# A change to a kernel

A Trainium2 kernel in Tile. Each change is traced through the code before it is run; then its result is given, and at the end why.

## The inputs

From the reference program:

~~~python
D_MODEL = 2048
BATCH = 1
SEQ = 256
DEPTH = 1
N_MEM = 256
N_MIXERS = 2
EXPAND = 2
INNER = EXPAND * D_MODEL
XA_HEADS = 4
XA_WIDTH = INNER // 4
XA_DIM = XA_WIDTH // XA_HEADS
MIX_WIDTH = INNER - XA_WIDTH
DN_HEAD_DIM = 128
DN_V_HEADS = MIX_WIDTH // DN_HEAD_DIM
DN_QK_HEADS = DN_V_HEADS // 2
DN_QK_WIDTH = DN_QK_HEADS * DN_HEAD_DIM
DN_CONV = 4
DN_CHUNK = 64
DN_MIX_COLS = 2 * DN_QK_WIDTH + MIX_WIDTH + 2 * DN_V_HEADS
DN_PROJ = DN_MIX_COLS + XA_WIDTH + INNER
SB_HEAD_DIM = 128
SB_HEADS = MIX_WIDTH // SB_HEAD_DIM
SB_BLOCK = 128
SB_MIX_COLS = 3 * MIX_WIDTH
SB_PROJ = SB_MIX_COLS + XA_WIDTH + INNER
EPS = 1e-6
D_MIX = D_MODEL
D_POOL = D_MIX // 2
POOL_WINDOWS = (2, 4, 8, 16)
N_POOL_GROUPS = len(POOL_WINDOWS)
POOL_GROUP = D_POOL // N_POOL_GROUPS
D_ATTN = D_MIX - D_POOL
N_HEADS = 8
HEAD_DIM = D_ATTN // N_HEADS
IDX_HEADS = 16
IDX_DIM = 64
INDEXER_SCALE = (IDX_HEADS * IDX_DIM) ** -0.5
MAX_TOPK = 256
Q_BLOCK = 128
N_BUCKETS = 32
MAX_DISTANCE = 128
def setup_inputs(seed=0):
    out = dict(first_inputs(seed))
    for name, value in second_inputs(seed + 1).items():
        if name != "x":
            out[name + "_2"] = value
    return out
def setup_inputs(seed=0):
    import zlib
    import numpy as np
    out = dict(_drawn_inputs(seed))
    spreads = {}
    factors = {'mem_norm_g': 8.0,
     'xa_q_norm_g': 8.0,
     'xa_k_norm_g': 8.0,
     'dn_out_norm_g': 3.756,
     'ln2_b_2': 2.79}
    for name, (base, spread) in spreads.items():
        noise = np.random.default_rng([zlib.crc32(name.encode()), seed]).standard_normal(out[name].shape)
        drawn = base * np.exp(spread * noise) if base else spread * noise
        out[name] = __import__('jax').numpy.asarray(drawn.astype(out[name].dtype))
    for name, factor in factors.items():
        out[name] = (out[name] * factor).astype(out[name].dtype)
    return out
~~~

## The kernel

This version passes the check below. Parts that the changes do not touch are left out, as marked.

~~~python
import math
from contextlib import ExitStack
import numpy as np
import concourse.bass as bass
import concourse.tile as tile
from concourse import mybir
from concourse._compat import with_exitstack
F32 = mybir.dt.float32
F32R = mybir.dt.float32r
BF16 = mybir.dt.bfloat16
U32 = mybir.dt.uint32
I32 = mybir.dt.int32
AF = mybir.ActivationFunctionType
OP = mybir.AluOpType
AX = mybir.AxisListType
PSUM = bass.MemoryType.PSUM
DRAM = bass.MemoryType.DRAM
D = 2048
T = 256
KT = D // 128
# ... lines 21 to 31 left out
class Stream:
# ... lines 33 to 56 left out
    def _split(self):
        if self.ns < len(self.src):
            while self.nl < min(self.ns + len(self._slots(self.raw_slots, self.ns)), len(self.src)):
# ... lines 60 to 63 left out
            h = pool.tile([128, 1024], F32R, name="wh" + name)
            l = pool.tile([128, 1024], F32R, name="wl" + name)
            for sl in self._pieces(self.ns):
                self.act.activation(out=h[:, sl], in_=r[:, sl], func=AF.Copy)
                self.dve.follow("A")
# ... lines 69 to 71 left out
    def prime(self, n):
        while self.nl < n:
            self._load()
    def ahead(self):
        while self.ns < min(self.ng + len(self._slots(self.split_slots, self.ns)), len(self.src)):
            self._split()
    def next(self, ahead=True):
        if ahead:
            self.ahead()
        while self.ns <= self.ng:
            self._split()
        p = self.parts.pop(self.ng)
        self.ng += 1
        return p
# ... lines 86 to 104 left out
def tile_blocks(ctx, tc, P, out, dbg=None, stop=None):
# ... lines 106 to 108 left out
    act = Paced(nc.scalar, "A", clk, lambda op, kw: 0.05 if op == "dma_start" else 0.22 + 0.75e-3 * _free(kw["out"]))
    dve = Paced(nc.vector, "V", clk, lambda op, kw: 0.16 + 1.04e-3 * max(
        _free(kw[n]) for n in ("out", "in_", "in_values") if n in kw))
    pool = Paced(nc.gpsimd, "G", clk, lambda op, kw: 1.0 if op == "dma_start" else 0.2 + 2.2e-3 * _free(kw["out"]))
# ... lines 113 to 115 left out
    def copy_act(out, in_):
        act.activation(out=out, in_=in_, func=AF.Copy)
    def tt(out, a, b, op):
        dve.tensor_tensor(out=out, in0=a, in1=b, op=op)
    def ts(out, a, s1, s2=None, op0=OP.mult, op1=OP.add):
        if s2 is None:
# ... lines 122 to 124 left out
    def stt(out, a, s, b, op0, op1, accum=None):
        if accum is None:
# ... lines 127 to 131 left out
    wpool = ctx.enter_context(tc.tile_pool(name="w", bufs=1))
# ... lines 133 to 138 left out
    def _take(side):
        s = free.pop(0)
        t = psp.tile([128, 512], F32, name=f"bank{s}")
        held[id(t)] = (s, side, t)
        side_held[0] += side
        return t
    def put(*ts_):
        for t in ts_:
            s, side, _ = held.pop(id(t))
            side_held[0] -= side
            free.append(s)
    def get(n=1):
        while side_held[0] + n > cap[0] or len(free) < n:
# ... lines 152 to 154 left out
    def bank():
        n = 0
        while not free:
            pump()
            n += 1
            assert n < 1000
        return _take(0)
# ... lines 162 to 167 left out
    ws = Stream(nc, act, dve, wpool, granules, 3, 3)
# ... lines 169 to 172 left out
    def rsqrt_dve(y, z, wk):
        ts(wk.bitcast(U32), z.bitcast(U32), 1, None, op0=OP.logical_shift_right)
        ts(y.bitcast(I32), wk.bitcast(I32), -1.0, float(0x5F3759DF))
        for _ in range(3):
            tt(wk, z, y, OP.mult)
            stt(wk, wk, -0.5, y, OP.mult, OP.mult)
            stt(y, wk, 1.5, y, OP.add, OP.mult)
    def rsqrt_act(y, z, wk):
# ... lines 181 to 184 left out
        stt(y, wk, 1.5, y, OP.add, OP.mult)
    sides = []
    mark = [0.0]
    def pump(n=1):
        for _ in range(n):
            if clk["P"] == mark[0]:
                clk["P"] += 0.4
            mark[0] = clk["P"]
            for g in list(sides):
                try:
                    next(g)
                except StopIteration:
                    sides.remove(g)
    def after(us):
        t = clk["P"] + us
        while clk["P"] < t:
            yield
    def on(engines="", lat=0.3):
        t = max([clk["P"]] + [clk[e] for e in engines]) + lat
        while clk["P"] < t:
            yield
    def spare(e, us):
        while clk[e] > clk["P"] + us:
# ... lines 208 to 210 left out
    def drain(g=None):
        while (g in sides) if g is not None else sides:
            pump()
    def later(done, c, m, pt):
        yield from on()
        keep = done(c, m, pt)
        if hasattr(keep, "send"):
            keep = yield from keep
        if not keep:
            put(pt)
    def wstat(n, xh, xl, nk, done, side=1, pre=None):
        for c0 in range(0, n, 2):
            m = min(2, n - c0)
            pt = bank()
            for c in range(m):
                for g in range(nk // 8):
                    wh, wl = (t.rearrange("p (k e) -> p k e", e=128) for t in ws.next())
                    for k in range(8):
                        kk = g * 8 + k
                        if pre is not None and c0 + c == 0:
                            pre(kk)
                        for i, (a, b) in enumerate(((wh, xh), (wh, xl), (wl, xh))):
                            pe.matmul(out=pt[:, c * 256:(c + 1) * 256], lhsT=a[:, k, :], rhs=b[:, kk, :],
                                      start=(kk == 0 and i == 0), stop=(kk == nk - 1 and i == 2))
# ... lines 235 to 240 stand in the diff
            for kk in range(nk):
                wh, wl = ws.next()
                if pre is not None and c == 0:
                    pre(kk)
                for e in range(8):
                    o = pts[e // 2][:, e % 2 * 256:e % 2 * 256 + 256]
                    for i, (a, b) in enumerate(((wh, xh), (wh, xl), (wl, xh))):
                        pe.matmul(out=o, lhsT=a[:, e * 128:e * 128 + 128], rhs=b[:, kk, :],
                                  start=(kk == 0 and i == 0 and e % 2 == 0),
                                  stop=(kk == nk - 1 and i == 2 and e % 2 == 1))
                    if e % 2 == 1:
                        pump()
            for e in range(4):
                sides.append(later(done, c * 8 + e * 2, 2, pts[e]))
    def xstat(n, xh, xl, nk, done, side=1, pre=None, hold=0):
        def mm(pt, m, kk, wh, wl, k):
            sl = slice(m * 128, m * 128 + 128)
            for i, (a, b) in enumerate(((xh, wh), (xh, wl), (xl, wh))):
                pe.matmul(out=pt, lhsT=a[:, kk, sl], rhs=b[:, k, :],
                          start=(kk == 0 and i == 0), stop=(kk == nk - 1 and i == 2))
        for c in range(n):
            pts = [bank(), bank()]
            late = []
            for g in range(nk // 2):
                held_back = c == n - 1 and g >= nk // 2 - hold
                wh, wl = (t.rearrange("p (k e) -> p k e", e=512) for t in ws.next(not held_back))
                for k in range(2):
                    kk = g * 2 + k
                    if pre is not None and c == 0:
                        pre(kk)
                    mm(pts[0], 0, kk, wh, wl, k)
                    if held_back:
                        late.append((kk, wh, wl, k))
                    else:
                        mm(pts[1], 1, kk, wh, wl, k)
                    pump(side)
            if late:
                sides.append(later(done, c, 0, pts[0]))
                for j, x in enumerate(late):
                    mm(pts[1], 1, *x)
                    pump(side)
                    if j == 2:
                        ws._split()
                sides.append(later(done, c, 1, pts[1]))
            else:
                for m in range(2):
                    sides.append(later(done, c, m, pts[m]))
    def xwide(n, xh, xl, nk, done, pre=None):
        for c in range(n):
            pts = [[bank() for _ in range(2)] for _ in range(2)]
            for kk in range(nk):
                wh, wl = ws.next()
                if pre is not None and c == 0:
                    pre(kk)
                for e in range(2):
                    for i, (a, b) in enumerate(((xh, wh), (xl, wh), (xh, wl))):
                        for m in range(2):
                            pe.matmul(out=pts[m][e], lhsT=a[:, kk, m * 128:m * 128 + 128], rhs=b[:, e * 512:e * 512 + 512],
                                      start=(kk == 0 and i == 0), stop=(kk == nk - 1 and i == 2))
                        if i % 2 or e:
                            pump()
            for e in range(2):
                for m in range(2):
                    sides.append(later(done, 2 * c + e, m, pts[m][e]))
# ... lines 305 to 312 stand in the diff
    b1 = ExitStack()
    ctx.callback(b1.close)
    p1 = b1.enter_context(tc.tile_pool(name="p1", bufs=1))
    tri = p1.tile([128, 128], F32, name="tri")
    pool.memset(tri, 1.0)
# ... lines 318 to 324 left out
    gcols = p1.tile([128, 2 * KT + 5], F32, name="gcols")
    act.dma_start(out=gcols, in_=P["gcols"])
    og = gcols[:, 2 * KT:2 * KT + 1]
    copy_act(ones, ones)
    gqk = p1.tile([128, 2], F32, name="gqk")
    tt(gqk, gcols[:, 2 * KT + 1:2 * KT + 3], gcols[:, 2 * KT + 3:2 * KT + 5], OP.mult)
    pk = ExitStack()
    kvp = pk.enter_context(tc.tile_pool(name="kvp", bufs=1, side="right"))
    mh = kvp.tile([128, KT, T], F32R, name="mh")
    ml = kvp.tile([128, KT, T], F32R, name="ml")
    mraw, xraw = y_t[:, :KT, :], y_t[:, KT:, :]
    for a in range(4):
        nc.sync.dma_start(out=mraw[:, a:a + 1, :], in_=P["memT"][:, a:a + 1, :])
        ws.prime(a + 1)
# ... lines 339 to 342 left out
    def split_mem(k):
        if k % 2 and k + 3 < KT:
            act.dma_start(out=mraw[:, k + 3:k + 5, :], in_=P["memT"][:, k + 3:k + 5, :])
        if k < KT:
            g = gcols[:, KT + k:KT + k + 1]
            ident_act(mh[:, k, :], mraw[:, k, :], scale=g)
            dve.follow("A")
            stt(ml[:, k, :], mraw[:, k, :], g, mh[:, k, :].bitcast(F32), OP.mult, OP.subtract)
    state = {"xexp": 0, "gates": False, "kv": 0, "rsm": False, "h": 0, "prep": 0, "done": 0, "inv": 0, "merged": 0, "kvm": False, "ssx": 0, "xa": 0, "evac": 0}
    MT0, MT = 8, 2
    def prep_h():
# ... lines 354 to 359 left out
        for k in range(0, KT, 4):
# ... lines 361 to 363 left out
        for m in range(2):
            for c in range(4):
                sl = mtok[m][:, c * 512:c * 512 + 512]
                act.activation(out=sl, in_=sl, func=AF.Square, accum_out=ssm[:, m, c:c + 1])
                yield from spare("A", 2)
        yield from on("A")
# ... lines 370 to 374 left out
        for k in range(0, KT, 4):
            act.activation(out=sq[k > 0], in_=xraw[:, k:k + 4, :], func=AF.Square)
            yield from on("A")
            if k:
                tt(sq[0], sq[0], sq[1], OP.add)
                yield from on("V")
        for w in (2, 1):
            tt(sq[0][:, :w, :], sq[0][:, :w, :], sq[0][:, w:2 * w, :], OP.add)
        yield from on("V", 2.5)
# ... lines 384 to 390 left out
        put(ps)
        rsqrt_dve(rx, zz, wkx)
        for k in range(KT):
            yield from spare("V", 3)
            stt(xraw[:, k, :], xraw[:, k, :], gcols[:, k:k + 1], rx, OP.mult, OP.mult)
            yield from on("V")
            copy_act(hh[:, k, :], xraw[:, k, :])
            dve.follow("A")
            tt(hl[:, k, :], xraw[:, k, :], hh[:, k, :].bitcast(F32), OP.subtract)
            state["h"] = k + 1
    sides.append(prep_h())
# ... lines 402 to 404 left out
    def kv_done(c, m, pt):
        while not state["rsm"]:
            yield
        yield from on("V")
        dst = ktok if c < 2 else vtok
        ident_act(dst[:, m, (c % 2) * 512:(c % 2) * 512 + 512], pt, scale=rsm[:, m:m + 1])
        if c == 1 and m == 1:
            sides.append(k_norm())
        state["kv"] += 1
    def k_norm():
        kTm.append(kvp.tile([128, 8, T], F32, name="kTm"))
# ... lines 416 to 419 left out
        yield from on("A")
        for m in range(2):
            for h in range(XH):
                act.activation(out=sqj, in_=ktok[:, m, h * 256:h * 256 + 256], func=AF.Square,
                               accum_out=ssk[:, m, h:h + 1])
                yield from spare("A", 2)
        yield from on("A")
# ... lines 427 to 429 left out
        for m in range(2):
            for h in range(XH):
                ts(ktok[:, m, h * 256:h * 256 + 256], ktok[:, m, h * 256:h * 256 + 256], rk[:, m, h:h + 1])
            yield from on("V")
        for c in range(0, 8, 2):
# ... lines 435 to 440 left out
            copy_act(kTm[0][:, c:c + 2, :].rearrange("p a t -> p (a t)"), ps)
            put(ps)
        state["kvm"] = True
    split_mem(0)
    ws._split()
    split_mem(1)
    xwide(2, mh, ml, KT, kv_done, pre=lambda k: split_mem(k + 2))
# ... lines 448 to 457 left out
    def gates(abT):
        yield from on("A")
# ... lines 460 to 465 left out
        tt(g["w0"], v[:, :NV, :], bc(adt[:, 1, :, None], [128, NV, 2]), OP.add)
        ts(g["w2"], v[:, NV:, :], -1.0, 80.0, op0=OP.mult, op1=OP.min)
        put(ps)
# ... lines 469 to 473 left out
        yield from on("A")
        ts(g["w2"], g["w2"], 1.0, None, op0=OP.add)
        dve.reciprocal(out=g["beta"], in_=g["w2"])
        stt(g["w0"], g["w0"], 0.0, g["w1"], OP.max, OP.add)
        stt(g["g"], g["w0"], -1.0, bc(adt[:, 0, :, None], [128, NV, 2]), OP.mult, OP.mult)
        yield from on("V")
# ... lines 480 to 487 left out
        yield from on("V")
# ... lines 489 to 492 left out
        copy_act(gct, ps[:48, 128:256])
        put(ps)
# ... lines 495 to 498 left out
    def ab_done(c0, m, pt):
        abT = kvp.tile([48, T], F32, name="abT")
        copy_act(abT, pt[:48, :T])
        sides.append(gates(abT))
    def xq_ss(h, sq):
        yield from on("A")
# ... lines 505 to 511 left out
        put(ps)
        state["ssx"] += 1
    def xq_done(c0, m, pt):
        sq = p1.tile([128, 2, T], F32, name="xsq", bufs=2)
        act.activation(out=sq, in_=pt.rearrange("p (c t) -> p c t", c=2), func=AF.Square)
        for c in range(2):
            ident_act(xqT[:, c0 + c, :], pt[:, c * T:(c + 1) * T], scale=gqk[:, c:c + 1])
        sides.append(xq_ss(c0 // 2, sq))
    xdone = set()
    def zx_done(c0, m, pt):
        while state["xexp"] < XH:
            yield
        yv = y_t[:, 24 + c0:26 + c0, :]
        pv = pt.rearrange("p (c t) -> p c t", c=2)
        if c0 in xdone:
            z = p1.tile([128, 2, T], F32, name="xsq", bufs=2)
            act.activation(out=z, in_=pv, func=AF.Silu)
            tt(yv, yv, z, OP.mult)
        else:
            act.activation(out=yv, in_=pv, func=AF.Silu)
        xdone.add(c0)
    rqx = p1.tile([128, 2, XH], F32, name="rqx")
    zqx = p1.tile([128, 2, XH], F32, name="zqx")
    def cross_scale():
        while state["ssx"] < XH or not state["kvm"] or state["kv"] < 8:
            yield
        yield from on("AV")
# ... lines 539 to 542 left out
    def cross(lane):
        for h in range(lane, XH, 4):
            while "rq" not in state:
# ... lines 546 to 558 left out
            yield from on("V")
# ... lines 560 to 562 left out
            yield from on("A")
# ... lines 564 to 566 left out
            yield from on("V")
# ... lines 568 to 573 left out
            copy_act(pT, ps.rearrange("p (m t) -> p m t", m=2))
            state["xexp"] += 1
            yield from on("A")
# ... lines 577 to 582 left out
            pv = ps.rearrange("p (c t) -> p c t", c=2)
            if 2 * h in xdone:
                tt(yv, yv, pv, OP.mult)
            else:
                copy_act(yv, pv)
            xdone.add(2 * h)
            put(ps)
    def need_h(k):
        while state["h"] <= k:
            pump()
    wide(1, hh, hl, KT, lambda c, m, pt: xq_done(c, m, pt), pre=need_h)
    xqT = kvp.tile([128, 8, T], F32, name="xqT")
    sides += [cross_scale()] + [cross(n) for n in range(XH)]
    wstat(1, hh, hl, KT, ab_done)
    for n in FILL["x"]:
        wstat(2, hh, hl, KT, lambda c0, m, pt, n=n: zx_done(2 * (n - NQK), 2, pt))
# ... lines 599 to 605 left out
    dnp = dn_stack.enter_context(tc.tile_pool(name="dnp", bufs=1, side="right"))
# ... lines 607 to 612 left out
    def conv(pt, ch, acc):
        for c in range(2):
            ident_act(acc[:, c, :], pt[:, c * T:(c + 1) * T], scale=taps[:, ch[c], 3:4])
        yield from on("A")
# ... lines 617 to 646 left out
    def z_done(i, pt):
# ... lines 648 to 650 left out
        pv = pt.rearrange("p (c t) -> p c t", c=2)
# ... lines 652 to 654 left out
        elif i in odone:
# ... lines 656 to 662 left out
        while i not in odone:
# ... lines 664 to 676 left out
    def preps():
        while not state["gates"]:
            yield
        nxt = gate_rows(0)
        for i in range(NQK):
# ... lines 682 to 684 left out
            while state["evac"] <= i or (i >= NQK - EARLY and NQK - 1 - i not in ydone):
# ... lines 686 to 688 left out
            pa, pv, pk_ = yield from get(3)
# ... lines 690 to 693 left out
            for v in range(2):
                for t in range(2):
                    pe.transpose(out=pv[:, (2 * v + t) * 128:(2 * v + t + 1) * 128],
                                 in_=vf[:, v, t * 128:t * 128 + 128], identity=ident)
            pe.transpose(out=pk_[:, :128], in_=h[0][:, 1, :], identity=ident)
            yield from on("A")
# ... lines 700 to 706 left out
            yield from on("V")
            ts(sm["zk"], sm["zk"], EPS, None, op0=OP.add)
# ... lines 709 to 717 left out
            copy_act(kt, pk_[:, :128])
# ... lines 719 to 724 left out
            pv4 = pv.rearrange("p (v t d) -> p v t d", v=2, t=2)
            vt4 = vt.rearrange("p (v t) d -> p v t d", t=2)
            yield from on("V")
            ts(sm["eq"], sm["eq"], 128.0 * EPS * EPS, None, op0=OP.add)
            for t in range(2):
                ident_act(vt4[:, :, t, :], pv4[:, :, t, :], scale=sm["sk"][:, t:t + 1])
            put(pv, pk_)
            yield from on("AV")
# ... lines 733 to 739 left out
            put(pa)
# ... lines 741 to 749 left out
    def inverts():
        for gi in range(NQK // GRP):
            while state["prep"] < (gi + 1) * GRP:
# ... lines 753 to 758 left out
            yield from on("G", 2.5)
            for j in range(31):
# ... lines 761 to 766 left out
                yield from spare("G", 2)
            yield
            while state["done"] < (gi - 1) * GRP:
# ... lines 770 to 776 left out
            yield from on("G", XD)
            for b in range(3):
                sl = slice(32 * b, 32 * b + 32)
                c0 = (0, 32, 0)[b]
                dve.transpose(out=XTg[sl, :, c0:c0 + 32], in_=Xg[sl, :, sl])
            yield from on("V")
            state["inv"] = gi + 1
    def merges():
        for gi in range(NQK // GRP):
            while state["inv"] <= gi:
# ... lines 787 to 789 left out
    def recurs():
        for gi in range(NQK // GRP):
            while state["merged"] <= gi:
# ... lines 793 to 795 left out
    def merge(gi):
# ... lines 797 to 807 left out
        for b in (32, 96):
            copy_act(Cb[b:b + 32, :, :32], pc[b:b + 32])
        yield from on("A")
# ... lines 811 to 820 left out
        put(psC)
        yield from on("AV")
        C2 = dnp.tile([128, M, 64], F32, name="Cb")
        for half in range(M // 8):
# ... lines 825 to 831 left out
            copy_act(C2[64:128, half * 8:half * 8 + 8, :], p2[64:128])
            yield from on("A")
# ... lines 834 to 839 left out
            put(ps)
        yield from on("A")
    def pair(gi, pr):
# ... lines 843 to 856 left out
        copy_act(u0, p4)
        for a in range(2):
            tt(u0d[:, a], u0[:, a], bc(hs[a]["ds"], [128, 2, 128]), OP.mult)
        yield from on("AV")
# ... lines 861 to 863 left out
        copy_act(S, p4)
        put(ps)
        yield from on("A")
# ... lines 867 to 872 left out
        for a in range(2):
            for v in range(2):
                h = 2 * (i0 + a) + v
                stt(hs[a]["vt"][:, 2 * v + 1, :], pks[0][:, a * 256 + v * 128:a * 256 + v * 128 + 128], gsm["nE"][:, h, 1:2],
                    hs[a]["vt"][:, 2 * v + 1, :], OP.mult, OP.add)
                ident_act(tq[:, a, v, :], pks[1][:, a * 256 + v * 128:a * 256 + v * 128 + 128], scale=gsm["E"][:, h, 1:2])
        put(*pks)
        yield from on("AV")
# ... lines 881 to 887 left out
        copy_act(u1, p4)
        put(ps)
        yield from on("A")
# ... lines 891 to 904 left out
        for a in range(2):
            pv = [p.rearrange("p (a v d) -> p a v d", a=2, v=2)[:, a] for p in po]
            ov = o[a].rearrange("p (v t) d -> p v t d", t=2)
            copy_act(ov[:, :, 0, :], pv[0])
            tt(ov[:, :, 1, :], pv[1], tq[:, a], OP.add)
        put(*po)
        yield from on("V")
# ... lines 912 to 914 left out
        yield from on("AV")
        for a in range(2):
            stt(sso[:, a].rearrange("p (v t) -> p v t", t=2), sso[:, a].rearrange("p (v t) -> p v t", t=2), 1.0 / 128,
                bc(hs[a]["eq"][:, None, :], [128, 2, 2]), OP.mult, OP.add)
        rsqrt_dve(rso, sso, wko)
        yield from on("V")
# ... lines 921 to 923 left out
        yield from on("AV")
        for a in range(2):
# ... lines 926 to 931 left out
            odone.add(i)
            put(ps)
            state["done"] = i + 1
# ... lines 935 to 940 left out
    sides += [recurs(), merges(), preps(), inverts()]
    for i in range(NQK):
        while state["done"] <= i - NB:
            pump()
        wstat(4, hh, hl, KT, head_done(i))
        for h in FILL.get(i, ()):
            while EARLY <= h < NQK and state["done"] <= min(h, NQK - 6):
                pump()
            wstat(2, hh, hl, KT, lambda c0, m, pt, h=h: z_done(h, pt))
    def split_y(k, n):
        copy_act(n[0], y_t[:, KO[k], :])
        dve.follow("A")
        tt(n[1], y_t[:, KO[k], :], n[0].bitcast(F32), OP.subtract)
    pts = [[bank(), bank()] for _ in range(2)]
    def out_mm(c, k0, k1, yh, yl, pre=None):
        for k in range(k0, k1, 2):
            wh, wl = (t.rearrange("p (k e) -> p k e", e=512) for t in ws.next())
            for kk in range(2):
                if pre is not None:
                    pre(k + kk)
                for m in range(2):
                    sl = slice(m * 128, m * 128 + 128)
                    for i, (a, b) in enumerate(((yh, wh), (yh, wl), (yl, wh))):
                        pe.matmul(out=pts[c % 2][m], lhsT=a[:, k - k0 + kk, sl], rhs=b[:, kk, :],
                                  start=(k + kk == 0 and i == 0), stop=(k + kk == 31 and i == 2))
                pump()
    for k in range(2):
        split_y(k, (hh[:, k, :], hl[:, k, :]))
    out_mm(0, 0, 16, hh, hl, pre=lambda k: k < 14 and split_y(k + 2, (hh[:, k + 2, :], hl[:, k + 2, :])))
    out_mm(1, 0, 16, hh, hl)
# ... lines 971 to 978 left out
    p2 = p2s.enter_context(tc.tile_pool(name="p2", bufs=1, side="right"))
    x1s = ExitStack()
    ctx.callback(x1s.close)
    x1p = x1s.enter_context(tc.tile_pool(name="x1p", bufs=1))
    x1 = x1p.tile([128, 2, D], F32, name="x1")
# ... lines 984 to 991 stand in the diff
        if m == 1:
            sides.append(x1_t(c))
    def x1_t(c):
        yield from on("V")
        for b in range(2):
# ... lines 997 to 1004 left out
            pv = ps.rearrange("p (a t) -> p a t", a=2)
            copy_act(gh[:, k:k + 2, :], pv)
            tt(gl[:, k:k + 2, :], pv, gh[:, k:k + 2, :].bitcast(F32), OP.subtract)
            put(ps)
            have[0] = k + 2
    have = [0]
    def need(k):
        while have[0] <= k:
            pump()
# ... lines 1014 to 1016 left out
    for c in range(4):
        if c > 1:
            pts[c % 2] = [bank(), bank()]
            out_mm(c, 0, 16, hh, hl)
        out_mm(c, 16, 32, yh, yl,
               pre=lambda k: c == 0 and k < 30 and split_y(k + 2, (yh[:, k - 14, :], yl[:, k - 14, :])))
        for m in range(2):
            sides.append(later(x1_done, c, m, pts[c % 2][m]))
# ... lines 1025 to 1033 left out
    p3 = p3s.enter_context(tc.tile_pool(name="p3", bufs=1, side="right"))
# ... lines 1035 to 1037 left out
    qiT = y_t[:, 0:8, :]
    qT = y_t[:, 8:16, :]
    kT = y_t[:, 16:24, :]
    vtk = y_t[:, 24:32, :].rearrange("p a t -> p (a t)").rearrange("p (m e) -> p m e", m=2)
    mxh, mxl = hh, hl
# ... lines 1043 to 1048 left out
    psc = p3.tile([128, 8], F32, name="psc")
    act.dma_start(out=psc, in_=P["pool_scale"])
    relb = p3.tile([32, 8], F32, name="relb")
    act.dma_start(out=relb, in_=P["rel_bias"])
    hot = p3.tile([32, 384], F32, name="hot", tag="pl", bufs=2)
    act.dma_start(out=hot, in_=P["bucket_hot"])
    inv = p3.tile([128, 16], F32, name="inv")
    pool.iota(inv, pattern=[[1, 16]], base=1, channel_multiplier=0, allow_small_or_imprecise_dtypes=True)
    bias_d = dram.tile([8, 128, 384], F32, name="bias_d")
    st2 = {"idx": False, "sel": [False, False], "qkv": False, "mixed": 0, "ready": [0] * 6}
    def bias_build():
        yield from after(2)
        ps = yield from get()
        pe.matmul(out=ps[:8, :384], lhsT=relb, rhs=hot, start=True, stop=True)
        yield from on()
        bt = p1.tile([8, 384], F32, name="bt", tag="xsq", bufs=2)
        copy_act(bt, ps[:8, :384])
        put(ps)
        pool.dma_start(out=bias_d, in_=bc(bt[:, None, :], [8, 128, 384]))
        yield
        for h in range(8):
            pool.dma_start(out=bias[:, h, :], in_=bass.AP(tensor=bias_d.tensor, offset=bias_d.offset + h * 128 * 384 + 127,
                                                          ap=[[383, 128], [1, T]]))
# ... lines 1072 to 1087 stand in the diff
        pool.dma_start(out=kiT[64:128, :], in_=kiT[:64, :])
        sides.append(wi_t())
    def wi_t():
        yield from on("A")
        ps = yield from get()
        for t in range(2):
            pe.transpose(out=ps[:, t * 16:t * 16 + 16], in_=wiT[:16, t * 128:t * 128 + 128], identity=ident[:16, :16])
        yield
        ts(wi, ps[:, :32].rearrange("p (t h) -> p t h", t=2), 1.0 / 32)
        put(ps)
        st2["idx"] = True
    SEL = {}
# ... lines 1100 to 1106 stand in the diff
            pss = yield from get(2)
            for q in range(2):
                for e in range(2):
                    b = 64 * e
                    pe.matmul(out=pss[e][:, q * 256:q * 256 + ns], lhsT=qiT[b:b + 64, hp + q, t * 128:t * 128 + 128],
                              rhs=kiT[b:b + 64, :ns], start=True, stop=True)
            yield from on()
            rls = []
            for e in range(2):
                rl = p1.tile([128, 2, T], F32, name="rl", tag="xsq", bufs=2)
                act.activation(out=rl[:, :, :ns], in_=pss[e].rearrange("p (q s) -> p q s", q=2)[:, :, :ns], func=AF.Relu)
                rls.append(rl)
            put(*pss)
            yield from on("A")
            for e in range(2):
                rl = rls[e]
                for q in range(2):
                    h = 2 * (hp + q) + e
                    w = wi[:, t, h:h + 1]
                    if h == 0:
                        ts(sc, rl[:, 0, :ns], w)
                    else:
                        stt(sc, rl[:, q, :ns], w, sc, OP.mult, OP.add)
            yield from spare("V", 4)
        dsl = sc[:, ns - 128:ns]
        tt(dsl, dsl, lmask, OP.add)
        m8 = p3.tile([128, 8], F32, name="m8", bufs=2)
        for r in range(8):
            dve.max(out=m8, in_=sc)
            dve.match_replace(out=sc, in_to_replace=m8, in_values=sc, imm_value=-3e38)
            yield from spare("V", 4)
        ts(sc, sc, -2e38, NEG, op0=OP.is_ge, op1=OP.mult)
        tt(dsl, dsl, lmask, OP.add)
        SEL[t] = sc
        yield
    def attend(t):
        while t not in SEL or not st2["qkv"]:
            yield
        yield from on("AV")
# ... lines 1146 to 1148 left out
        for hp in range(4):
            ps = yield from get()
            for e in range(2):
                pe.matmul(out=ps[:, e * 256:e * 256 + ns], lhsT=qT[:, 2 * hp + e, t * 128:t * 128 + 128],
                          rhs=kT[:, 2 * hp + e, :ns], start=True, stop=True)
            yield from on()
            stt(L[:, 2 * hp:2 * hp + 2, :], ps.rearrange("p (e s) -> p e s", e=2)[:, :, :ns], 128.0 ** -0.5,
                bias[:, 2 * hp:2 * hp + 2, T - ns:], OP.mult, OP.add)
            put(ps)
        tt(L, L, bc(SEL[t][:, None, :], [128, 8, ns]), OP.add)
# ... lines 1159 to 1162 left out
        yield from on("V")
        for h in range(8):
            act.activation(out=L[:, h, :], in_=L[:, h, :], func=AF.Exp, bias=mx[:, h:h + 1], accum_out=sm[:, h:h + 1])
        yield from on("A")
        dve.reciprocal(out=sm, in_=sm)
        for h in range(8):
            ts(L[:, h, :], L[:, h, :], sm[:, h:h + 1])
            if h % 4 == 3:
                yield from on("V")
        for h4 in range(0, 8, 4):
            pT = p3.tile([128, 4, 2, 128], F32, name="pT2")
            for q in range(nb):
# ... lines 1175 to 1178 left out
                copy_act(pT[:, :, q, :], ps.rearrange("p (e t) -> p e t", e=4))
                put(ps)
                yield from on("A")
# ... lines 1182 to 1188 left out
            pv = ps.rearrange("p (e t) -> p e t", e=4)
            copy_act(mxh[:, 6 + h4:10 + h4, sl], pv)
            tt(mxl[:, 6 + h4:10 + h4, sl], pv, mxh[:, 6 + h4:10 + h4, sl].bitcast(F32), OP.subtract)
            put(ps)
            st2["ready"][4 + h4 // 4] = t
    def v_done(c, m, pt):
        copy_act(vtk[:, m, c * 512:c * 512 + 512], pt)
        st2["qkv"] = c == 1 and m == 1
    PADW = 16
    pads = [p3.tile([128, 2, PADW + T], F32, name=f"pad{n}") for n in range(3)]
    for n in range(3):
        pool.memset(pads[n], 0.0)
    def pool_done(c0, m, pt):
# ... lines 1202 to 1211 stand in the diff
            sh = 1 << s
            tt(b[:, :, PADW:], a[:, :, PADW:], a[:, :, PADW - sh:PADW + T - sh], OP.add)
            a = b
        pl = p3.tile([128, 2, T], F32, name="pl", bufs=2)
        w = 2 << g
        ts(pl[:, :, w:], a[:, :, PADW + w:], 1.0 / w)
        tt(pl[:, :, :w], a[:, :, PADW:PADW + w], bc(inv[:, None, :w], [128, 2, w]), OP.mult)
        tt(pl, pl, R[:, :, PADW:], OP.subtract)
        sides.append(pool_mix(g, pl, pw))
    def pool_mix(g, pl, pw):
        p0 = 8 if g == 3 else 0
        yield from on("AV", 2.0)
        ps = yield from get()
        for d in range(2):
            for c in range(2):
                pe.matmul(out=ps[:, d * 256:d * 256 + 256], lhsT=pw[:, c, d * 128:d * 128 + 128], rhs=pl[:, c, :],
# ... lines 1228 to 1232 left out
        for d in range(2):
            k = 2 * g + d
            sl = ps[:, d * 256:d * 256 + 256]
            stt(mxl[:, k + p0, :], sl, psc[:, k:k + 1], mxh[:, k + p0, :].bitcast(F32), OP.mult, OP.subtract)
        put(ps)
# ... lines 1238 to 1250 stand in the diff
    if stop == "mix2":
        return
    lncol = p1.tile([128, 2 * KT], F32, name="lncol", tag="gcols")
    act.dma_start(out=lncol, in_=P["ln1cols"])
    n_d = dram.tile([2, 128, D], F32, name="n_d")
# ... lines 1256 to 1260 left out
    def o2_done(c, m, pt):
        sl = x1[:, m, c * 512:c * 512 + 512]
        stt(sl, sl, ALPHA, pt, OP.mult, OP.add)
# ... lines 1264 to 1266 left out
    def need_mix(k):
        while not st2["ready"][MIXED[k // 2]]:
            pump()
    xstat(4, mxh, mxl, KT, o2_done, pre=need_mix, hold=3)
# ... lines 1271 to 1273 left out
    ts(mv[:, :, 1:2], mv[:, :, 1:2], LN_EPS, None, op0=OP.add)
    rsqrt_act(rs1, mv[:, :, 1:2], wk1)
    stt(nm1, mv[:, :, 0:1], -1.0, rs1, OP.mult, OP.mult)
    def ln_part(c0, c1):
        for m in range(2):
            sl = x1[:, m, c0:c1]
# ... lines 1280 to 1283 left out
    def ln_t(k2):
        if k2 >= 8:
            return
        ps = bank()
# ... lines 1288 to 1294 left out
        for a in range(2):
            ts(hf[:, a, :], ps[:, a * 256:a * 256 + 256], lncol[:, k + a:k + a + 1], lncol[:, KT + k + a:KT + k + a + 1])
            if k2 == 0:
                copy_act(hh[:, a, :], hf[:, a, :])
        for a in range(2) if k2 == 0 else ():
            tt(hl[:, a, :], hf[:, a, :], hh[:, a, :].bitcast(F32), OP.subtract)
        if k2:
            copy_act(hh[:, k:k + 2, :], hf)
            tt(hl[:, k:k + 2, :], hf, hh[:, k:k + 2, :].bitcast(F32), OP.subtract)
        put(ps)
# ... lines 1305 to 1311 left out
    sides.append(ln_next())
    def ln_ahead(k):
        if k and k % 2 == 0:
            ln_t(k // 2 + 1)
        elif k in (3, 5):
# ... lines 1317 to 1321 left out
    wide(1, hh, hl, KT, lambda c, m, pt: q_done(c, m, pt), pre=ln_ahead)
# ... lines 1323 to 1328 left out
    gp = gs.enter_context(tc.tile_pool(name="gp", bufs=1, side="right"))
    G = gp.tile([128, 128, T], F32, name="G")
    rs_ = ExitStack()
    ctx.callback(rs_.close)
    rp = rs_.enter_context(tc.tile_pool(name="rp", bufs=1, side="right"))
    pickT = rp.tile([128, 2, T], BF16, name="pickT")
    iof = rp.tile([128, 128], BF16, name="iof")
    ghl = rp.tile([128, 2, T], F32R, name="ghl")
    pool.iota(iof, pattern=[[1, 128]], base=0, channel_multiplier=0, allow_small_or_imprecise_dtypes=True)
    def carve(b0, shape, dt=F32):
        n = int(np.prod(shape))
        v = G[:, b0:, :].rearrange("p b t -> p (b t)")[:, :n]
        if dt != F32:
            v = v.bitcast(dt)
        if len(shape) > 1:
            names = "abcde"[:len(shape)]
            v = v.rearrange("p (%s) -> p %s" % (" ".join(names), " ".join(names)),
# ... lines 1346 to 1353 left out
    cand = carve(101, [16, 16])
    wrk = carve(100, [256])
    eq = carve(92, [128, 16])
    idf = carve(90, [2, 8, 2, 16])
    pab = carve(88, [2, 2, 128])
# ... lines 1359 to 1365 stand in the diff
    def top16(v, ix, src, work):
        dve.max(out=v[:, 0:8], in_=src)
        dve.max_index(out=ix[:, 0:8], in_max=v[:, 0:8], in_values=src)
        dve.match_replace(out=work, in_to_replace=v[:, 0:8], in_values=src, imm_value=-3e38)
        dve.max(out=v[:, 8:16], in_=work)
# ... lines 1371 to 1373 left out
    def route():
        for h in range(8):
            while st4["q"] <= h:
# ... lines 1377 to 1384 left out
            copy_act(s, ps.rearrange("p (t f k) -> p t f k", t=2, f=2))
            put(ps)
            yield from on("A")
            for t in range(2):
                for f in range(2):
                    top16(vals[:, t, h, f, :], idxs[:, t, h, f, :], s[:, t, f, :], wrk[:, :128])
                    yield from spare("V", SV)
                tt(cand, bc(vals[:, t, h, 0, :, None], [128, 16, 16]), bc(vals[:, t, h, 1, None, :], [128, 16, 16]), OP.add)
                top16(best[:, t, h, :], pos[:, t, h, :], cand.rearrange("p a b -> p (a b)"), wrk)
                yield from spare("V", SV)
        dve.tensor_copy(out=idf, in_=idxs)
        sm = rp.tile([128, 2, 8], F32, name="smg")
# ... lines 1397 to 1412 left out
        for t in range(2):
            for f in range(2):
                tt(eq, bc(iof[:, None, :16], [128, 128, 16]), bc(pab[:, f, t, :, None], [128, 128, 16]), OP.is_equal)
                yield from spare("V", SV)
                tt(eq4, eq4, bc(idf[:, t, :, f, None, :], [128, 8, 16, 16]), OP.mult)
                yield from spare("V", SV)
                dve.reduce_sum(out=pk[:, t, f, :], in_=eq, axis=AX.X)
                yield from spare("V", SV)
        for t in range(2):
# ... lines 1422 to 1426 left out
            copy_act(pickT[:, :, sl], ps[:, :256].rearrange("p (j t) -> p j t", j=2))
            copy_act(ghl[:, 0, sl], ps[:, 256:384])
            dve.follow("A")
            tt(ghl[:, 1, sl], ps[:, 256:384], ghl[:, 0, sl].bitcast(F32), OP.subtract)
            put(ps)
        yield
# ... lines 1433 to 1438 stand in the diff
            oj = rp.tile([128, 2, 128], F32R, name="oj", bufs=2)
            sl = slice(t0, t0 + 2)
            tt(oi, bc(iof[:, None, :], [128, 2, 128]), bc(pickT[:, 0, sl, None], [128, 2, 128]), OP.is_equal)
            tt(oj, bc(iof[:, None, :], [128, 2, 128]), bc(pickT[:, 1, sl, None], [128, 2, 128]), OP.is_equal)
            ohs[t0] = oi, oj
        def gated(t0):
            og2 = rp.tile([128, 2, 2, 128], F32R, name="og2")
            for a in range(2):
                for p in range(2):
                    act.activation(out=og2[:, a, p, :], in_=ohs[t0][0][:, a, :], func=AF.Copy,
                                   scale=ghl[:, p, t0 + a:t0 + a + 1].bitcast(F32))
            ohs[t0] += (og2,)
        def into(t0):
            ps, w, wg = sums.pop(t0)
            ib = st4["ib"]
            sl = slice(t0, t0 + 2)
            if ib < 128:
                tt(G[:, ib:, sl], wg[:, ib:], w[:, 1, ib:], OP.add)
            if ib:
                tt(wg[:, :ib], wg[:, :ib], w[:, 1, :ib], OP.add)
                tt(G[:, :ib, sl], G[:, :ib, sl], wg[:, :ib], OP.mult)
            put(ps)
            st4["t0"] = t0 + 2
        one_hots(0)
        one_hots(2)
        yield from on("V")
        gated(0)
        ready = clk["A"], clk["V"]
        for t0 in range(0, T, 2):
            while clk["P"] < max(ready) - 0.4:
# ... lines 1469 to 1471 left out
            _, oj, og2 = ohs.pop(t0)
# ... lines 1473 to 1475 left out
            if t0:
                into(t0 - 2)
            yield from on()
            w = ps.rearrange("p (t h i) -> p h i t", t=2, h=2)
            wg = rp.tile([128, 128, 2], F32, name="wg", bufs=2)
            if t0 + 2 < T:
                gated(t0 + 2)
                ra = clk["A"]
            copy_act(wg, w[:, 0])
            sums[t0] = ps, w, wg
            if t0 + 4 < T:
                one_hots(t0 + 4)
            ready = ra, clk["V"]
            while clk["P"] < t + TICK:
# ... lines 1490 to 1495 left out
    def split_h(i):
        i = i % 128
        tag, n = EH[i % 4]
        if n == 1:
            e = rp.tile([128, 2, T], F32R, name="e" + tag, tag=tag)
            a, b = e[:, 0, :], e[:, 1, :]
        else:
            a, b = (rp.tile([128, T], F32R, name="e" + tag, tag=tag, bufs=2) for _ in range(2))
        copy_act(a, G[:, i, :])
        dve.follow("A")
# ... lines 1506 to 1531 stand in the diff
    hres = vp.tile([128, 2, D], F32, name="hres")
    row = [vp.tile([128, D], F32, name=f"row{n}") for n in range(2)]
    small = rp.tile([128, 64], F32, name="small", tag="pickT")
    bst2 = small[:, :48].rearrange("p (m c s) -> p m c s", m=2, c=4)
    mv2 = small[:, 48:52].rearrange("p (m s) -> p m s", m=2)
    rs2, wk2, nm2 = (small[:, n:n + 2].rearrange("p (m s) -> p m s", s=1) for n in (52, 54, 56))
    dg = rp.tile([128, 2, 128], F32, name="dg", tag="gt")
# ... lines 1539 to 1562 left out
    def res_chunk(c):
        sl = slice(c * 512, c * 512 + 512)
        for m in range(2):
            tt(hres[:, m, sl], hres[:, m, sl], row[0][:, sl], OP.mult)
            yield from spare("V", 3)
            tt(hres[:, m, sl], hres[:, m, sl], row[1][:, sl], OP.add)
            yield from spare("V", 3)
    def v_sum(n, m, pt):
        if "ffn" in dbg:
            fd = vp.tile([128, 512], F32, name="fd")
            copy_act(fd, pt)
            pool.dma_start(out=dbg["ffn"][:, m, n * 512:n * 512 + 512], in_=fd)
        sl = hres[:, m, n * 512:n * 512 + 512]
        stt(sl, sl, ALPHA, pt, OP.mult, OP.add)
        dve.bn_stats(out=bst2[:, m, n, :], in_=sl)
    def v_sum_g(n, m, pt):
        sl = slice(n * 512, n * 512 + 512)
        yield from spare("V", 2)
        stt(hres[:, m, sl], hres[:, m, sl], ALPHA, pt, OP.mult, OP.add)
        put(pt)
        yield from spare("V", 2)
        dve.bn_stats(out=bst2[:, m, n, :], in_=hres[:, m, sl])
        yield from spare("V", 2)
# ... lines 1586 to 1592 left out
    sides.append(residual())
    for half in range(2):
        acc = [[bank() for _ in range(2)] for _ in range(2)]
        last = []
        for i in range(128):
            if half == 0 or i < 126:
                split_h(i + 2)
            e, w = HS.pop(i), ws.next()
            v_mm(i, 0, acc, e, w)
            if half == 1 and i >= 125:
                last.append((i, e, w))
            else:
                v_mm(i, 1, acc, e, w)
            pump()
        for i, e, w in last:
            v_mm(i, 1, acc, e, w)
        if half == 0:
            while not st5["res"]:
                pump()
            for m in range(2):
                for n in range(2):
                    sides.append(later(v_sum_g, n, m, acc[m][n]))
    drain()
    fin = [[bank() for _ in range(2)] for _ in range(2)]
# ... lines 1617 to 1622 left out
    def finish(m):
        for n in (2, 3):
# ... lines 1625 to 1627 left out
            pool.tensor_tensor(out=sl, in0=sl, in1=row[1][:, cs], op=OP.add)
            store(m, n)
        for n in (0, 1):
            sl = hres[:, m, n * 512:n * 512 + 512]
            stt(sl, sl, rs2[:, m, :], fin[m][n], OP.mult, OP.add)
            store(m, n)
    for m in range(2):
# ... lines 1635 to 1638 left out
        ts(z, z, LN_EPS, None, op0=OP.add)
# ... lines 1640 to 1645 left out
        stt(y, wk, 1.5, y, OP.add, OP.mult)
# ... lines 1647 to 1738 left out
~~~

## The check

Each version is built for the chip and then run in the instruction-level simulator with its race detector on. The run must end, and the outputs must be finite and agree with the reference within bounds. A version can fail by a data race, a semaphore race, a deadlock, NaN or inf, wrong values, a read of memory that it has not written, or a refusal by the build. The simulator fills memory that was never written with NaN and refuses most reads of bytes that still belong to an earlier tile. Tile gives a tile its slot at its first write; tiles of one tag take their slots in the order in which the code first writes them, while other ready work may be reordered; a deadlock over slots is found when the kernel is built. The race detector takes semaphore waits and drains, with what follows from them, as order. Queue order serves between TensorE's matmuls and transposes, except in the row-tile case below; on another engine it does not order a compute instruction's write after an earlier compute instruction's read, whatever the distance. It also counts as data races, when nothing orders them, two engines on one PSUM bank and 32-partition quadrant, reads included; two matmuls from different row tiles of one tiling mode into one bank and quadrant; and two Pool instructions in which different Q7 cores both read or both write the same 16 partitions, the cores being counted from each operand's start partition. A wait on an engine's compute instruction covers its earlier compute instructions. Most reads of SBUF or PSUM bytes last written under another tensor's name are refused, padding included.

## Change 1, to the kernel above

~~~diff
--- before.py
+++ after.py
@@ -235,6 +235,30 @@
                         if k % 2 == 1:
                             pump(side)
             sides.append(later(done, c0, m, pt))
+    def wpair(n, x, nk, done, side=1, pre=None):
+        for c in range(n):
+            pt = bank()
+            for g in range(nk // 8):
+                wh, wl = (t.rearrange("p (k e) -> p k e", e=128) for t in ws.next())
+                for k in range(8):
+                    kk = g * 8 + k
+                    if pre is not None and c == 0:
+                        pre(kk)
+                    def both(start, stop):
+                        pe.matmul(out=pt, lhsT=wh[:, k, :], rhs=x[:, kk].rearrange("p a t -> p (a t)"), start=start, stop=stop)
+                    def rest(stop):
+                        pe.matmul(out=pt[:, 256:], lhsT=wl[:, k, :], rhs=x[:, kk, 0, :], start=False, stop=stop)
+                    if kk < nk - 1:
+                        both(kk == 0, False)
+                        rest(False)
+                    else:
+                        rest(False)
+                        both(False, True)
+                    if k % 2 == 1:
+                        pump(side)
+            sides.append(later(done, c, 1, pt))
+    def join(out, pt):
+        tt(out, pt[:, :256], pt[:, 256:], OP.add)
     def wide(n, xh, xl, nk, done, pre=None):
         for c in range(n):
             pts = [bank() for _ in range(4)]
@@ -305,8 +329,8 @@
     hs = ExitStack()
     ctx.callback(hs.close)
     hp = hs.enter_context(tc.tile_pool(name="hp", bufs=1))
-    hh = hp.tile([128, KT, T], F32R, name="hh")
-    hl = hp.tile([128, KT, T], F32R, name="hl")
+    hx = hp.tile([128, KT, 2, T], F32R, name="hx")
+    hh, hl = hx[:, :, 0, :], hx[:, :, 1, :]
     wx = ExitStack()
     ctx.callback(wx.close)
     ws.lend(wx.enter_context(tc.tile_pool(name="wx", bufs=1)), start.get("w_q", len(granules)))
@@ -984,8 +1008,8 @@
     act.dma_start(out=x1, in_=P["x"].rearrange("m p d -> p m d"))
     yh = p2.tile([128, 16, T], F32R, name="yh")
     yl = p2.tile([128, 16, T], F32R, name="yl")
-    gh = x1p.tile([128, KT, T], F32R, name="gh")
-    gl = x1p.tile([128, KT, T], F32R, name="gl")
+    gx = x1p.tile([128, KT, 2, T], F32R, name="gx")
+    gh, gl = gx[:, :, 0, :], gx[:, :, 1, :]
     def x1_done(c, m, pt):
         sl = x1[:, m, c * 512:c * 512 + 512]
         tt(sl, sl, pt, OP.add)
@@ -1072,16 +1096,10 @@
         dve.reciprocal(out=inv, in_=inv)
     sides.append(bias_build())
     def idx_done(c0, m, pt):
-        c0 += 2
-        if c0 < 10:
-            copy_act(qiT[:, c0 - 2:c0, :], pt.rearrange("p (c t) -> p c t", c=2))
-            if c0 == 8:
-                sides.append(select(0))
-                sides.append(select(1))
-        elif c0 < 18:
-            copy_act(qT[:, c0 - 10:c0 - 8, :], pt.rearrange("p (c t) -> p c t", c=2))
-        else:
-            copy_act(kT[:, c0 - 18:c0 - 16, :], pt.rearrange("p (c t) -> p c t", c=2))
+        join((qiT, qT, kT)[c0 // 8][:, c0 % 8, :], pt)
+        if c0 == 7:
+            sides.append(select(0))
+            sides.append(select(1))
     def ki_done(c0, m, pt):
         copy_act(kiT, pt[:, :T])
         copy_act(wiT, pt[64:80, :T])
@@ -1100,7 +1118,7 @@
     def select(t):
         while not st2["idx"]:
             yield
-        yield from on("A")
+        yield from on("AV")
         ns = 128 * (t + 1)
         sc = p3.tile([128, T], F32, name=f"sc{t}")[:, :ns]
         for hp in range(0, 8, 2):
@@ -1202,10 +1220,12 @@
         g = c0 // 2
         while st2["mixed"] < g - 1:
             yield
+        R = pads[0]
+        join(R[:, c0 % 2, PADW:], pt)
+        if c0 % 2 == 0:
+            return
         pw = p3.tile([128, 2, 256], F32, name="pw", bufs=2)
         pool.dma_start(out=pw, in_=P["pool_w"][g])
-        R = pads[0]
-        copy_act(R[:, :, PADW:], pt.rearrange("p (c t) -> p c t", c=2))
         a = R
         for s in range(g + 1):
             b = pads[1 + s % 2]
@@ -1238,13 +1258,13 @@
         st2["mixed"] += 1
         st2["ready"][g] = 1
     wstat(1, gh, gl, KT, ki_done, pre=need)
-    wstat(24, gh, gl, KT, idx_done)
+    wpair(24, gx, KT, idx_done)
     xstat(2, gh, gl, KT, v_done)
     def attend_all():
         yield from attend(0)
         yield from attend(1)
     sides.append(attend_all())
-    wstat(8, gh, gl, KT, pool_done)
+    wpair(8, gx, KT, pool_done)
     if "mix2" in dbg:
         drain()
         pool.dma_start(out=dbg["mix2"], in_=mxh.bitcast(F32))
@@ -1359,7 +1379,7 @@
     pk = carve(84, [2, 3, 128])
     sk = carve(83, [2, 128])
     act.dma_start(out=sk, in_=P["sk"])
-    st4 = {"q": 0, "t0": 0, "ib": 0}
+    st4 = {"q": 0, "t0": 0, "ib": 0, "open": False}
     def q_done(c0, m, pt):
         copy_act(qp[:, c0:c0 + 2, :], pt.rearrange("p (c t) -> p c t", c=2))
         st4["q"] = c0 // 2 + 1
@@ -1433,6 +1453,8 @@
         sides.append(gate())
     def gate():
         st4["on"] = True
+        while st4["open"]:
+            yield
         ohs, sums = {}, {}
         def one_hots(t0):
             oi = rp.tile([128, 2, 128], BF16, name="oi", bufs=2)
@@ -1506,26 +1528,33 @@
         tt(b, G[:, i, :], a.bitcast(F32), OP.subtract)
         HS[i] = (a, b)
     def u_done(c0, m, pt):
-        t0 = st4["t0"]
         assert c0 < 82 or "on" in st4
-        pv = pt.rearrange("p (c t) -> p c t", c=2)
-        g = G[:, c0:c0 + 2, :]
-        if t0 == 0:
-            act.activation(out=g, in_=pv, func=AF.Gelu)
-        else:
-            for c in range(2):
-                gt = rp.tile([128, T], F32, name="gt")
-                act.activation(out=gt, in_=pv[:, c, :], func=AF.Gelu)
-                tt(g[:, c, :t0], g[:, c, :t0], gt[:, :t0], OP.mult)
-                if t0 < T:
-                    dve.tensor_copy(out=g[:, c, t0:], in_=gt[:, t0:])
-        st4["ib"] = c0 + 2
+        while st4["ib"] < c0:
+            yield
+        g = G[:, c0, :]
+        early = "on" not in st4
+        gt = g if early else rp.tile([128, T], F32, name="gt")
+        st4["open"] = early
+        join(gt, pt)
+        put(pt)
+        yield from on("V")
+        act.activation(out=gt, in_=gt, func=AF.Gelu)
+        st4["open"] = False
+        if not early:
+            yield from on("A", 0.1)
+            t0 = st4["t0"]
+            if t0:
+                tt(g[:, :t0], g[:, :t0], gt[:, :t0], OP.mult)
+            if t0 < T:
+                dve.tensor_copy(out=g[:, t0:], in_=gt[:, t0:])
+        st4["ib"] = c0 + 1
+        return True
     sides.append(route())
     wide(1, hh, hl, KT, lambda c, m, pt: q_done(c + 8, m, pt))
     if stop == "route":
         drain()
         return
-    wstat(128, hh, hl, KT, u_done)
+    wpair(128, hx, KT, u_done)
     drain()
     hs.close()
     vp = ctx.enter_context(tc.tile_pool(name="vp", bufs=1))
~~~

### Trace

1. The diff, in order:
 - `wpair` is new: one bank per 128-column chunk, `x[:, kk]` flattened to 512 moving columns, two matmuls per k where `wstat` used three.
 - `join` is new: one VectorE add of the two halves of a bank.
 - `hh`/`hl` become slices of one tile `hx` in `hp`; `gh`/`gl` become slices of `gx` in `x1p`.
 - `idx_done` writes one chunk of `qiT`, `qT` or `kT` by `join`; `select` waits on "AV".
 - `pool_done` joins one chunk into `pads[0]` and returns at even `c0`.
 - Three `wstat` calls (24, 8 and 128 chunks) become `wpair`.
 - `st4` gains "open"; `gate` waits on it.
 - `u_done` becomes a serial generator that puts its own bank and returns True.

2. Arithmetic of `wpair`. `both` has `lhsT=wh[:, k, :]` and a 512-column rhs: columns 0..255 of `pt` get wh·xh, columns 256..511 get wh·xl. `rest` adds wl·xh in columns 256..511. Their sum is the same three products as `wstat`. With nk=16: kk=0 runs `both(True, False)` and then `rest`; kk=7 runs both with start False; kk=15 runs `rest(False)` and then `both(False, True)`. The start covers the whole bank, and every later write accumulates on bits that are set. The output is 512 fp32 values, which is one 2 KiB bank. Both matmuls are on TensorE with full 128 rows, so there are no row tiles. This closes.

3. Is the weight stream consumed alike? `wstat` takes nk//8 = 2 granules per chunk, and 24 chunks take 48. `wpair(24)` takes 2 per c, also 48, in the same order. The closures `both` and `rest` are called inside the trip that defines them, so late binding of `k` does no harm. This closes.

4. The tile layout. `hx` is [128,16,2,256] fp32r, 32 KiB per partition, against 16+16 before; `gx` is likewise. `x[:, kk]` is 2·256 contiguous elements, so "p a t -> p (a t)" has unit step. `hh[:, k, :]` keeps unit step inside. No bytes are added.

5. Now `join`: `tt(out, pt[:, :256], pt[:, 256:], OP.add)`. `tt` is printed as `dve.tensor_tensor(out=out, in0=a, in1=b, op=op)`. `pt` comes from `bank()`, which returns `psp.tile([128, 512], F32, ...)`, and it is the matmul output, so it is in PSUM. Are both inputs of one VectorE instruction then in PSUM? Yes: in0 is columns 0..255 and in1 is columns 256..511 of the same PSUM bank. The Trainium skill's page "PSUM — Partial Sum Buffer" states that a VectorE instruction may take at most one tensor input from PSUM, and that with two the second reads as zeros without an error. The exceptions are pointer scalars and the inputs of the match-load pairs; `in1` is a 256-column tensor and falls under neither.

6. Does any printed code of the kernel do the same? `into` adds `wg` and `w[:, 1]`, but `copy_act(wg, w[:, 0])` first moves one half to SBUF. `tt(ov[:, :, 1, :], pv[1], tq[:, a], OP.add)` has `tq` written by `ident_act` into SBUF. `tt(gl..., pv, gh...)` has one PSUM input. `stt(sl, sl, ALPHA, pt, ...)` has one. So the two-PSUM form is new with `join`, and its operand pair is not legal by the page.

7. Reach of `join`. First call: `idx_done` with c0=0, writing `qiT[:, 0, :]`. It runs on all 24 chunks, on 8 chunks of `pool_done` and on 128 of `u_done`. No branch avoids it. If it is not refused, silicon as described returns only wh·xh and drops both correction products from the indexer, attention, pool and expert activations. The discrete choice in `select` makes that visible. A refusal at build would come before any of this.

8. `idx_done` indices: c0=0..7 go to `qiT` 0..7, 8..15 to `qT`, 16..23 to `kT`, as the removed offsets did in pairs. `select` starts at c0==7, after `qiT` is fully traced. It is no generator, so `later` puts the bank. This closes.

9. `pool_done`: c0=0 joins into `pads[0][:, 0, 16:]` and returns; c0=1 joins half 1, loads `pw` and runs the window sums. For c0=2 the write of `R` follows the reads of g=0 in trace order, and Tile records that dependency. At g=2 both chunks wait for `mixed >= 1`, and at g=3 for `mixed >= 2`; at most four of these banks are parked. The limit behind `cap` is left out, so the bank margin is not totalled; nothing printed shows a cycle.

10. `u_done`: a chunk waits while `ib < c0`, so only one is past the wait at a time. Could two `gt` tiles of one buffer interleave? The next one starts only after `ib` is raised, and its `join` is traced after the last reader of the old one. `put(pt)` then `return True` gives keep=True in `later`, so there is no double put. Early chunks write `G[:, c0, :]` directly.

11. Gate against an open early chunk: `route` sets "on" through `gate`, which yields while "open" is True. "open" turns False in the same resumption that sets `ib = c0 + 1`, so `into` never sees a half-written column counted or missed. For non-early chunks `t0` is read after the last yield, and the multiply and copy for columns below and from t0 are traced at once. The assert `c0 < 82 or "on" in st4` keeps early writes at columns 0..81, below the lowest printed carve at 83. This closes.

12. Ranking. Logic, granule counts, space and slot order close. The certain fault is `join`: an illegal operand pair, met on every schedule at its first tracing in `idx_done`. Two forms remain: the builder rejects the instruction, or the second input reads as zero and the values are wrong. A rule of operand placement is visible when the instruction is built, so refusal is the more likely and the earlier; wrong values are the second possibility. The forecast is that the build refuses the kernel over two PSUM inputs to one VectorE add.

Verdict before the run: the build refuses it (chance of passing: 10 in 100).

### Result

The version was refused by the build.

~~~text
AssertionError: tensor_tensor: in0 and in1 cannot both be in PSUM; an instruction reads at most one non-scalar input from PSUM (copy one to SBUF first)
  line 1099, in idx_done: join((qiT, qT, kT)[c0 // 8][:, c0 % 8, :], pt)
  line 261, in join: tt(out, pt[:, :256], pt[:, 256:], OP.add)
  line 119, in tt: dve.tensor_tensor(out=out, in0=a, in1=b, op=op)
  line 97, in call: return f(*a, **kw)
~~~

## Trying a fix

Step 5 found this: the message's in0 and in1 are `pt[:, :256]` and `pt[:, 256:]` in `join`, first met from `idx_done`. One half has to pass through SBUF; mending `join` itself also cures `pool_done` and `u_done`.

~~~diff
--- before.py
+++ after.py
@@ -259,5 +259,7 @@
             sides.append(later(done, c, 1, pt))
     def join(out, pt):
-        tt(out, pt[:, :256], pt[:, 256:], OP.add)
+        copy_act(out, pt[:, :256])
+        dve.follow("A")
+        tt(out, out, pt[:, 256:], OP.add)
     def wide(n, xh, xl, nk, done, pre=None):
         for c in range(n):
~~~

ScalarE moves the first half into `out`, and the VectorE add then has one PSUM input. Its read of `out` makes Tile order it after the copy, so the two engines do not meet in the bank. No tile or byte is added. The risks are later faults that the refusal hid: bank pressure in `pool_done`, or pacing that brings `route` too late for the assert at chunk 82. Both look less likely than a pass. Chance of passing: 77 in 100.

The patched version deadlocked.

~~~text
DeadlockException: Deadlock detected!
Tile pw_12660 (needed by I-12661, InstDMACopy from kernel.py::97) is waiting for a slot of tag 'pw' (without tag= or offset=, a tile's tag is its name) of pool 'p3' (bufs=2); all of that tag's slots are held by pw_12380, pw_12505.
Tile wrawwraw2_11224 (needed by I-11225, InstDMACopy from kernel.py::54) is waiting for a slot of tag 'wrawwraw2' (without tag= or offset=, a tile's tag is its name) of pool 'w' (bufs=1); all of that tag's slots are held by wrawwraw2_11038.
Tile rl_11165 (needed by I-11166, InstActivation from kernel.py::97) is waiting for a slot of tag 'xsq' of pool 'p1' (bufs=2); all of that tag's slots are held by rl_11155, rl_11157.
If the tiles on a line above must be live at the same time, raise bufs= for their tag or give some of them another tag.
  line 1766, in kernel: with tile.TileContext(nc) as tc:
~~~

### A second try, on top of the first

The build now accepts `join`, so the first cause held; a slot fault behind it shows. Every `rl` shares tag `xsq`, bufs=2. One `select` writes `rl_11155` and `rl_11157`, then yields at `on("A")` before tracing their `stt` readers. The other can then trace `rl_11165`, whose activation needs a slot freed by those readers. Copies traced in between, likely those of `join` or a weight split, sit behind it on ScalarE, and the VectorE work that needs them sits before the readers: a cycle. The waits for `wrawwraw2` and `pw` likely follow from that stall. `join` altered the pacing that had kept the two generators apart. A repair can trace all readers of one pair before the next pair is written; a flag does so without bytes, where more bufs would need space.

~~~diff
--- before.py
+++ after.py
@@ -1082,5 +1082,5 @@
     pool.iota(inv, pattern=[[1, 16]], base=1, channel_multiplier=0, allow_small_or_imprecise_dtypes=True)
     bias_d = dram.tile([8, 128, 384], F32, name="bias_d")
-    st2 = {"idx": False, "sel": [False, False], "qkv": False, "mixed": 0, "ready": [0] * 6}
+    st2 = {"idx": False, "sel": [False, False], "qkv": False, "mixed": 0, "ready": [0] * 6, "rl": False}
     def bias_build():
         yield from after(2)
@@ -1132,4 +1132,7 @@
                               rhs=kiT[b:b + 64, :ns], start=True, stop=True)
             yield from on()
+            while st2["rl"]:
+                yield
+            st2["rl"] = True
             rls = []
             for e in range(2):
@@ -1148,4 +1151,5 @@
                     else:
                         stt(sc, rl[:, q, :ns], w, sc, OP.mult, OP.add)
+            st2["rl"] = False
             yield from spare("V", 4)
         dsl = sc[:, ns - 128:ns]
~~~

With the flag, every reader of one `rl` pair stands in the trace before the next pair is written, so no slot waits on a later instruction. The holder of the flag has already put its banks and needs only the clocks, so the waiting generator cannot block it. The waiter keeps two banks a little longer. The remaining risk is a fault in the later parts, such as the assert at chunk 82, or another blocked tag; neither shows in the printed lines. Chance of passing: 73 in 100.

The patched version passed the check.

The pass confirms that one half moved through SBUF is accepted and that the flag ends the deadlock. The patch cures both faults for the check, untried on a chip. It gives up interleaving the two `rl` stages. Which work closed the cycle was guessed at left-out lines, and that `join` alone "altered the pacing" was not tested: `wpair` and `on("AV")` changed too. "No slot waits on a later instruction" is shown for `rl` only.

## Why change 1 failed

The operand rule decides the refusal: a VectorE instruction may read at most one non-scalar input from PSUM, as the build and the Trainium skill's page "PSUM — Partial Sum Buffer" both say. Before the change, ScalarE evacuated these banks with one PSUM input per instruction: `copy_act` in `idx_done` and `pool_done`, and the Gelu activation in `u_done`.

The second fault is one of slots. A tag's tiles are written first in code order, and a write that waits for a slot needs the slot's readers to be able to run. Between the `rl` writes of a `select` and their readers stands a yield, and the printed code sets no bound there on what the other `select` traces. Before the change, likely only the pacing kept the pairs apart; the kernel then passed.

On a chip. The build refuses this version, so no program exists and nothing reaches a chip.

The trace in hindsight. Step 5 decided the refusal. Step 6 set the new form against `into` and others that copy one side out first; it covers printed code only. Steps 7 and 12 left open refusal or a second input read as zeros; the result settles that as refusal. The call counts 24, 8 and 128, the 32 KiB of `hx`, the bounds `mixed >= 1` and `mixed >= 2`, and the 48 granules all recount correctly.

Step 12's closing of slot order was too wide. Step 10 examined the slot of `gt`, but no step examined tag `xsq`, which the two `select` generators share and on which the first patched version deadlocked. That deadlock was met with `join` already patched to use ScalarE, so it is not shown for the change's own form. Step 9 rested on a left-out limit behind `cap`, and step 11 on the lowest printed carve; the patched version passed with both in place.

To carry over. When a VectorE instruction has two tensor inputs, as in an add of the two halves of a matmul bank, trace both to their memory: at most one non-scalar input may be in PSUM, so the other has to be in SBUF. Where two generators share a tag and yield between writing a tile and tracing its readers, check whether the other can ask in between for a slot that only those readers free, and whether the readers can still run while that write waits; new pacing can bring such a cycle out.
